# A change to a kernel

A Trainium2 kernel in raw Bass. Each change is traced through the code before it is run; then its result is given, and at the end why.

## The inputs

From the reference program:

~~~python
D_MODEL = 1024
BATCH = 1
SEQ = 128
DEPTH = 2
DEC_BATCH = 1
DEC_SEQ = 512
PAST_LEN = 128
GRID_W = 64
N_MIXERS = 2
N_ATTN_LAYERS = (DEPTH + 1) // 2
N_SSM_LAYERS = DEPTH // 2
N_HEADS = 16
N_KV_HEADS = 4
HEAD_DIM = 64
Q_WIDTH = N_HEADS * HEAD_DIM
KV_WIDTH = N_KV_HEADS * HEAD_DIM
WINDOW = 128
BLOCK = 128
ROPE_BASE = 10000.0
SSM_WIDTH = D_MODEL
SSM_GROUP = 16
N_GROUPS = SSM_WIDTH // SSM_GROUP
STATE = 64
SSM_CHUNK = 128
D_FF = -(-8 * D_MODEL // (3 * 256)) * 256
DN_ALPHA = (2 * DEPTH) ** 0.25
DN_BETA = (8 * DEPTH) ** -0.25
LN_EPS = 1e-5
NEG_INF = -1e30
kernel_name = "hybrid_swa_s5_diffusion_step"
~~~

The reference program's inputs, by name, type and shape:

~~~text
x_prompt: float32 [1, 128, 1024]
x_sample: float32 [1, 512, 1024]
cache_k: float32 [1, 1, 128, 4, 64]
cache_v: float32 [1, 1, 128, 4, 64]
state_ssm_re: float32 [1, 1, 2, 64, 64]
state_ssm_im: float32 [1, 1, 2, 64, 64]
c: float32 [1, 1024]
c_ctx: float32 [1024]
w_ada: float32 [2, 1024, 6144]
b_ada: float32 [2, 6144]
ln_g: float32 [2, 2, 1024]
ln_b: float32 [2, 2, 1024]
w_qkv: float32 [1, 1024, 1536]
w_o: float32 [1, 1024, 1024]
attn_sink: float32 [1, 16]
ssm_w_in: float32 [1, 1024, 1024]
ssm_lam_re: float32 [1, 2, 64, 64]
ssm_lam_im: float32 [1, 2, 64, 64]
ssm_log_dt: float32 [1, 2, 64]
ssm_b_re: float32 [1, 2, 64, 64, 16]
ssm_b_im: float32 [1, 2, 64, 64, 16]
ssm_c_re: float32 [1, 2, 64, 16, 64]
ssm_c_im: float32 [1, 2, 64, 16, 64]
ssm_d: float32 [1, 1024]
ssm_w_glu: float32 [1, 1024, 2048]
ssm_w_out: float32 [1, 1024, 1024]
ffn_w1: float32 [2, 1024, 2816]
ffn_w3: float32 [2, 1024, 2816]
ffn_w2: float32 [2, 2816, 1024]
~~~

## The kernel

This version passes the check below. Parts that the changes do not touch are left out, as marked.

~~~python
from contextlib import ExitStack, nullcontext
import numpy as np
import concourse.bass as bass
from concourse import mybir
ACT = mybir.ActivationFunctionType
ALU = mybir.AluOpType
AXIS_X = mybir.AxisListType.X
F32 = mybir.dt.float32
F32R = mybir.dt.float32r
P = 128
D = 1024
KT = D // P
CTX = 128
LAT = 512
TOK = CTX + LAT
# ... lines 16 to 21 left out
GROUPS = 64
GCH = 16
STATE = 64
# ... lines 25 to 33 left out
MODQ = 6 * KT
PHASES = [(0, 8), (8, 8), (16, 6)]
# ... lines 36 to 42 stand in the diff
BASE, COUNT = {}, {}
_at = 0
for _name, _n in STAGES:
    BASE[_name], COUNT[_name] = _at, _n
# ... lines 47 to 53 left out
PAIRS_BEFORE, _at = {}, 0
for _name, _n in STAGES:
    PAIRS_BEFORE[_name] = _at
# ... lines 57 to 91 left out
def hybrid_step(nc, I, O):
    ctx = ExitStack()
    with ctx:
# ... lines 95 to 99 left out
        def place(name, shape, dt=F32, at=None):
            size = int(np.prod(shape[1:])) * 4
            size = (size + 31) // 32 * 32
            where = top[0] if at is None else at
            t = nc.alloc_sbuf_tensor_at(name, shape, dt, offset=where)
            if at is None:
                top[0] += size
            return t, where + size
# ... lines 108 to 122 left out
        XH = sb("XH", [P, KT, TOK], F32R)
        XL = sb("XL", [P, KT, TOK], F32R)
        AR, AI = sb("AR", [P, 2, GROUPS]), sb("AI", [P, 2, GROUPS])
        H0, FINS = sb("H0", [P, 2, GROUPS]), sb("FINS", [P, 2, GROUPS])
        common_end = top[0]
        HH, e = place("HH", [P, KT, TOK], F32R, at=common_end)
        HL, e = place("HL", [P, KT, TOK], F32R, at=e)
        GT, e = place("GT", [P, 2, TOK], at=e)
        HT, ffn_end = place("HT", [P, 2, TOK], at=e)
        ACC, _e = place("ACC", [P, TOK], at=nc.sbuf_usable_end // 32 * 32 - 4 * TOK)
# ... lines 133 to 145 left out
        S, e = place("S", [P, 8, 4 * P], at=e)
# ... lines 147 to 155 left out
        xh_at = common_end - 4 * 512 - 2 * KT * TOK * 4
        G, e = place("G", [P, 2, 2, 8, 9, GCH], at=xh_at)
# ... lines 158 to 166 stand in the diff
        SIN, e = place("SIN", [GROUPS, P], at=e)
# ... lines 168 to 181 stand in the diff
        POW, e = place("POW", [P, 2, 9, GROUPS], at=e)
        POWB, e = place("POWB", [P, 2, 8, GROUPS], at=e)
        POWC, e = place("POWC", [P, 3, 9, GROUPS], at=e)
        BB, e = place("BB", [P, 2, GROUPS, GCH], at=e)
# ... lines 186 to 192 stand in the diff
        ST, st_end = place("ST", [P, TOK // CHUNK + 2, 2, GROUPS], at=common_end + 4 * KT * TOK)
        UT, _e = place("UT", [P, KT, TOK], at=common_end + 4 * KT * TOK)
        YC, e = place("YC", [NCHUNK, 2, CHUNK, P], at=common_end + 4 * KT * TOK)
        YIN, e = place("YIN", [P, KT, TOK], at=e)
        assert e <= st_end
        BT, _e = place("BT", [P, 2, 8, 2, P], at=st_end)
# ... lines 199 to 209 left out
        OUTN, _e = place("OUTN", [P, 2, D], at=common_end)
        assert e <= nc.sbuf_usable_end, (e, nc.sbuf_usable_end)
        PS = psum("PS", [P, 8, 512])
# ... lines 213 to 221 left out
        psum_free = sem("psum_free")
        silu_done = sem("silu_done")
        hid_hi = sem("hid_hi")
        hid_lo = sem("hid_lo")
# ... lines 226 to 248 left out
        xl_ready = sem("xl_ready")
# ... lines 250 to 255 left out
        (att_t, att_kv, att_qrot, att_s, att_max, att_stat, att_exp, att_p, att_tr, att_pt,
         att_pv, att_oh, att_ol) = [sem("att_" + x) for x in (
             "t", "kv", "qrot", "s", "max", "stat", "exp", "p", "tr", "pt", "pv", "oh", "ol")]
        ATTN_DMAS = 8
        (ssm_in, ssm_a, ssm_v, ssm_t, g_ready, kern_ps, ks_copied, ks_ready, bp_ready, bpv_ready, bt_ps, bt_ready,
         inc_ps, inc_a, inc_v, scan_t, scan_done, ent_a, ent_v, y_ps, y_ready, yt_ps, fin_ps,
         fin_ready, fin_out, gelu_done, gelu_hi, gelu_lo) = [sem("s5_" + x) for x in (
             "in", "a", "v", "t", "g", "kern_ps", "ks_copied", "ks", "bp", "bpv", "bt_ps", "bt",
             "inc_ps", "inc_a", "inc_v", "scan_t", "scan", "ent_a", "ent_v", "y_ps", "y", "yt_ps",
             "fin_ps", "fin", "fin_out", "gelu", "gelu_hi", "gelu_lo")]
        cp_out, bt_out, ks_out = [[sem(f"s5_{x}_out{u}") for u in range(2)] for x in ("cp", "bt", "ks")]
        u_out, u_in = [[sem(f"s5_u_{x}{half}") for half in range(2)] for x in ("out", "in")]
        bt_in = [sem(f"s5_bt_in{u}") for u in range(2)]
        cp_in = [sem(f"s5_cp_in{u}") for u in range(2)]
# ... lines 270 to 277 stand in the diff
                w = I["w_qkv"][0].rearrange("(k p) n -> p k n", p=P)
                if isinstance(i, int) and i == 2:
                    return [(full, w[:, :, D + P * u:D + P * u + P])]
                return [(RAW[:, u, :, HD * h:HD * h + HD], w[:, :, bass.ds(512 * i + 256 * h + HD * u, HD)])
                        for h in range(2)]
            if name == "wo":
                w = I["w_o"][0].rearrange("(b h j d) n -> b h d j n", b=2, h=2, j=4)
                return [(RAW[HD * h:HD * h + HD, u, 4 * b:4 * b + 4, :], w[b, h][:, :, bass.ds(512 * i + P * u, P)])
                        for b in range(2) for h in range(2)]
            if name.startswith("up"):
                layer, ph = int(name[2]), int(name[3])
                w = I["ffn_w1" if u % 2 == 0 else "ffn_w3"][layer].rearrange("(k p) n -> p k n", p=P)
                return [(full, w[:, :, bass.ds(PHASES[ph][0] * P + 256 * i + P * (u // 2), P)])]
            if name.startswith("down"):
                layer, ph = int(name[4]), int(name[5])
# ... lines 293 to 301 left out
        def load_turn(sp, name, i, first=False, after_ada=0):
# ... lines 303 to 315 left out
        def load_ada(sp, first, count, dense=None):
            layer, col = divmod(first, MODQ)
# ... lines 318 to 352 left out
        def pe_stage(pe, name, moving_h, moving_l, kt=KT, ready=None, count=0):
# ... lines 354 to 392 left out
        ADA_PARTS = [(0, 0, 2, 3, 0), (0, 2, 6, 7, 0), (1, 0, 2, 7, P), (1, 2, 6, 7, 0)]
# ... lines 394 to 402 left out
        def pool_ada(part):
            g = nc.gpsimd
            layer, first, end, bank, c0 = ADA_PARTS[part]
            for group in range(GROUPS_IN[part - 1], GROUPS_IN[part]):
                g.wait_ge(rows_read, group + 1)
                at = SLOTS * P * group - MODQ * P * layer
                g.dma_start(M_SCR[layer][:, at:at + SLOTS * P], ROWS[:, group % 2, :]).then_inc(rows_out[group % 2], 16)
# ... lines 410 to 429 left out
        def pe_mods(pe, part):
            layer, first, end, bank, c0 = ADA_PARTS[part]
# ... lines 432 to 435 left out
        def pe_ffn(pe, layer, r):
            for ph, (_first, n) in enumerate(PHASES):
                up, down = f"up{layer}{ph}", f"down{layer}{ph}"
                pe_stage(pe, up, XH, XL, ready=xl_ready, count=r * KT)
                pe_stage(pe, down, HH, HL, n, ready=hid_lo, count=PAIRS_BEFORE[up])
        def pe_norm(pe, q):
            pe.wait_ge(ln_sum, q + 1)
            for h in range(2):
                ins = nc.tensor.matmul(PS[:, h, 0:HALF], MEANW[:, :], ACC[:, HALF * h:HALF * h + HALF],
                                       start=True, stop=True)
            ins.then_inc(ln_mean, 1)
            for k in range(KT):
                pe.wait_ge(ln_sq, KT * q + k + 1)
                for h in range(2):
                    ins = nc.tensor.matmul(PS[:, 2 + h, 0:HALF], MEANW[:, :], SQ[:, k % 2, HALF * h:HALF * h + HALF],
                                           start=(k == 0), stop=(k == KT - 1))
# ... lines 452 to 458 stand in the diff
                    n = base + SLOTS * i + 2 * c
                    nc.scalar.wait_ge(pe_done, n + 1)
                    nc.scalar.activation(by_half(GT[:, c, :]), halves(4 * c), func).then_inc(silu_done, 1)
                    if not last:
                        split_hi(n + SLOTS, 2 * c, ada=ada_before(name))
                        split_hi(n + SLOTS + 1, 2 * c + 1, ada=ada_before(name))
                    nc.scalar.wait_ge(psum_free, n + 2)
                    nc.scalar.activation(HH[:, bass.ds(2 * i + c, 1), :].rearrange("p a t -> p (a t)"),
                                         HT[:, c, :], ACT.Copy).then_inc(hid_hi, 1)
            stage_loop(nc.scalar, name, body)
        def dve_gated(name, pairs_before):
            base = BASE[name]
            def body(i, last):
                for c in range(2):
                    n = base + SLOTS * i + 2 * c
                    pair = pairs_before + 2 * i + c
                    nc.vector.wait_ge(silu_done, pair + 1)
                    nc.vector.wait_ge(pe_done, n + 2)
                    if pairs_before:
                        nc.vector.wait_ge(hid_lo, pair - 1)
                    nc.vector.tensor_tensor(by_half(HT[:, c, :]), halves(4 * c + 2), by_half(GT[:, c, :]),
                                            ALU.mult).then_inc(psum_free, 2)
                    if not last:
                        split_lo(n + SLOTS, 2 * c)
                        split_lo(n + SLOTS + 1, 2 * c + 1)
                    nc.vector.wait_ge(hid_hi, pair + 1)
                    one = bass.ds(2 * i + c, 1)
                    nc.vector.tensor_tensor(HL[:, one, :].rearrange("p a t -> p (a t)"), HT[:, c, :],
                                            HH[:, one, :].rearrange("p a t -> p (a t)").bitcast(F32),
                                            ALU.subtract).then_inc(hid_lo, 1)
            stage_loop(nc.vector, name, body)
        def act_split_only(name):
            base = BASE[name]
            def body(i, last):
                for u in range(SLOTS):
                    if not last:
                        split_hi(base + SLOTS * i + u + SLOTS, u, ada=ada_before(name))
            stage_loop(nc.scalar, name, body)
        def stream_parts(permuted):
            if not permuted:
# ... lines 499 to 505 stand in the diff
            def add_to_sum(k):
                v.wait_ge(psum_free, base + k + 1)
# ... lines 508 to 510 left out
            def body(i, last):
                for u in range(SLOTS):
# ... lines 513 to 524 left out
                    ins.then_inc(psum_free, 1)
# ... lines 526 to 539 left out
        def dve_store(name, dest):
            base = BASE[name]
            def body(i, last):
                for u in range(SLOTS):
                    n = base + SLOTS * i + u
                    nc.vector.wait_ge(pe_done, n + 1)
                    nc.vector.tensor_copy(by_half(dest[:, bass.ds(SLOTS * i + u, 1), :].rearrange("p a t -> p (a t)")),
                                          halves(2 * u)).then_inc(psum_free, 1)
                    if not last:
                        split_lo(n + SLOTS, u)
            stage_loop(nc.vector, name, body)
        def dve_mods(part):
            v = nc.vector
            layer, first, end, bank, c0 = ADA_PARTS[part]
# ... lines 554 to 601 left out
            a.activation(RSTD[:, :], STD[:, :], ACT.Exp, scale=-0.5).then_inc(ln_std, 1)
        def act_norm_shift(q, k):
# ... lines 604 to 610 stand in the diff
            a.activation(dst, src, ACT.Identity, bias=PV2[:, KT * q + k:KT * q + k + 1]).then_inc(ln_x, 1)
        def dve_modulate(r, layer, shift, before):
            v = nc.vector
            def low(k):
                v.wait_ge(xh_ready, KT * r + k + 1)
                v.tensor_tensor(XL[:, k, :], XM[:, k % 2, :], XH[:, k, :].bitcast(F32), ALU.subtract).then_inc(xl_ready, 1)
            for k in range(KT):
                before(k)
                if k >= 2:
                    v.wait_ge(xl_ready, KT * r + k - 1)
# ... lines 621 to 635 left out
        def act_high(r, k):
            a = nc.scalar
            a.wait_ge(xm_ready, KT * r + k + 1)
            a.activation(XH[:, k, :], XM[:, k % 2, :], ACT.Copy).then_inc(xh_ready, 1)
        def dve_norm_modulate(q, r, layer, shift):
            dve_norm(q)
            def before(k):
                if k == 0:
                    dve_norm_scale(q, 0)
                if k < KT - 1:
                    dve_norm_scale(q, k + 1)
                nc.vector.wait_ge(ln_x, KT * q + k + 1)
            dve_modulate(r, layer, shift, before)
        def act_norm_modulate(q, r):
            act_norm(q)
            act_norm_shift(q, 0)
            for k in range(KT):
                if k < KT - 1:
                    act_norm_shift(q, k + 1)
                act_high(r, k)
        qkv_end = BASE["wo"]
        STEPS = [(block, B, h) for block in (None, 0, 1, 2, 3) for B in range(2) for h in range(2)]
# ... lines 658 to 776 left out
        def act_attention():
            a = nc.scalar
            act_exp(0)
            for t, (block, B, h) in enumerate(STEPS):
# ... lines 781 to 792 left out
                a.activation(attended(XH, block, B, slice(HD * h, HD * h + HD)), pv_out(h), ACT.Copy).then_inc(att_oh, 1)
# ... lines 794 to 807 left out
        def pe_attention(pe):
            pe.wait_ge(att_kv, 5)
            pe_scores(pe, 0)
            for t, (block, B, h) in enumerate(STEPS):
# ... lines 812 to 825 left out
                if t >= 2:
                    pe.wait_ge(att_ol, t - 1)
# ... lines 828 to 833 left out
        NB = GROUPS // 8
        FWD, BWD = slice(0, STATE), slice(STATE, P)
        def complex_mult(eng, chn, out_re, out_im, ar, ai, br, bi, t1, t2, minus_bi=None):
            chn.link(eng.tensor_tensor(t1, ar, br, ALU.mult))
            chn.link(eng.tensor_tensor(t2, ai, bi, ALU.mult))
            chn.link(eng.tensor_tensor(out_re, t1, t2, ALU.subtract))
            chn.link(eng.tensor_tensor(t1, ar, bi if minus_bi is None else minus_bi, ALU.mult))
# ... lines 841 to 847 stand in the diff
            sp.dma_start(GM[:, 4], by_group(I["state_ssm_re"][0, 0])).then_inc(ssm_in, 16)
            sp.dma_start(GM[:, 5], by_group(I["state_ssm_im"][0, 0])).then_inc(ssm_in, 16)
            for d in range(2):
                sp.dma_start(LDT[:, d:d + 1], I["ssm_log_dt"][0, d].rearrange("(g a) -> g a", a=1)).then_inc(ssm_in, 16)
            for r, nm in enumerate(("re", "im")):
                for d in range(2):
                    rows = slice(STATE * d, STATE * d + STATE)
                    sp.dma_start(BN[rows, r], I["ssm_b_" + nm][0, d].rearrange("g p m -> p g m")).then_inc(ssm_in, 16)
                    sp.dma_start(CN[:, r, :, d, :], I["ssm_c_" + nm][0, d].rearrange("g n p -> (g n) p")
                                 .rearrange("(T q) p -> q T p", q=P)).then_inc(ssm_in, 16)
# ... lines 858 to 864 stand in the diff
            a.wait_ge(ssm_v, 1)
            a.activation(MAG[:, :], ZR[:, :], ACT.Exp).then_inc(ssm_a, 1)
# ... lines 867 to 872 stand in the diff
                a.wait_ge(ssm_t, 2 + n)
                a.activation(CT[:, n // 2, 4 * (n % 2):4 * (n % 2) + 4, :].rearrange("p a n -> p (a n)"),
                             PS[:, 4 + n, :], ACT.Copy).then_inc(ssm_a, 1)
            a.wait_ge(ssm_v, 4)
            a.activation(POWB[0:64], POW[0:64, :, 0:8, :][:, :, ::-1, :], ACT.Copy).then_inc(ssm_a, 1)
            a.activation(POWB[64:P], POW[64:P, :, 0:8, :], ACT.Copy).then_inc(ssm_a, 1)
            a.activation(POWC[0:64, 0:2], POW[0:64], ACT.Copy).then_inc(ssm_a, 1)
# ... lines 880 to 886 stand in the diff
            v.wait_ge(ssm_in, 16 * SSM_DMAS)
            v.wait_ge(ssm_a, 1)
            dp = lambda t: t[:, :].rearrange("g (d p) -> g d p", d=2)
            dt = LDT[:, :].unsqueeze(2).to_broadcast([GROUPS, 2, STATE])
            tt(dp(ZR), LAM[:, 0], dt, ALU.mult).then_inc(ssm_v, 1)
            chn.link(tt(dp(ZI), LAM[:, 1], dt, ALU.mult))
            chn.link(ts(T1[:, :], ZI[:, :], 1.0 / (2 * np.pi), None, ALU.mult))
# ... lines 894 to 897 left out
            ts(ZI[:, :], ZI[:, :], 3.1415925, -3.1415925, ALU.min, ALU.max).then_inc(ssm_v, 1)
            v.wait_ge(ssm_a, 4)
# ... lines 900 to 908 left out
            chn.link(tt(T2[:, :], T2[:, :], T3[:, :], ALU.add))
            chn.link(v.reciprocal(T2[:, :], T2[:, :]))
            chn.link(tt(gm(2), T1[:, :], lam(0), ALU.mult))
            chn.link(tt(T3[:, :], gm(1), lam(1), ALU.mult))
            chn.link(tt(gm(2), gm(2), T3[:, :], ALU.add))
            chn.link(tt(gm(2), gm(2), T2[:, :], ALU.mult))
            chn.link(tt(gm(3), gm(1), lam(0), ALU.mult))
# ... lines 916 to 921 stand in the diff
            chn.link(v.tensor_copy(POW[:, :, 1, :], AC[:, 0:2, :]))
            for have in (1, 2, 4):
# ... lines 924 to 931 left out
                else:
                    ins.then_inc(ssm_v, 1)
            v.wait_ge(ssm_v, 4)
# ... lines 935 to 937 left out
            chn.link(ts(AI[:, 1, :], POW[:, 1, 8, :], -1.0, None, ALU.mult))
            chn.link(v.tensor_copy(H0[:, :, :], AC[:, 4:6, :]))
            wide = [t[:, 0:1024].rearrange("p (g m) -> p g m", m=GCH) for t in (W1, W2)]
            coef = lambda r: AC[:, 2 + r, :].unsqueeze(2).to_broadcast([P, GROUPS, GCH])
            complex_mult(v, chn, BB[:, 0], BB[:, 1], BN[:, 0], BN[:, 1], coef(0), coef(1), *wide).then_inc(ssm_v, 1)
            v.tensor_tensor(DI[:, :, :], DB[:, :].rearrange("p (g n) -> p g n", n=GCH),
                            IDENT[0:GCH, 0:GCH].unsqueeze(1).to_broadcast([GCH, GROUPS, GCH]), ALU.mult).then_inc(ssm_v, 1)
# ... lines 945 to 950 stand in the diff
                ins = nc.tensor.transpose(PS[:, 0, GROUPS * r:GROUPS * r + GROUPS], GM[:, r].rearrange("g d p -> g (d p)"),
                                          IDENT[0:GROUPS, 0:GROUPS])
            ins.then_inc(ssm_t, 1)
            for n in range(4):
                for T in range(4):
                    ins = nc.tensor.transpose(PS[:, 4 + n, P * T:P * T + P],
                                              CN[:, n // 2, 4 * (n % 2) + T].rearrange("q d p -> q (d p)"), IDENT[:, :])
                ins.then_inc(ssm_t, 1)
# ... lines 959 to 965 left out
        def dve_kernels(T, slot):
            v = nc.vector
            v.wait_ge(ks_copied, 3 * T + 3)
            mid = KS[:, slot, :, 7 * GCH:8 * GCH]
            v_link(v.tensor_tensor(mid, mid, KM[:, slot], ALU.add))
            v.tensor_tensor(mid, mid, DI[:, bass.ds(8 * T, 8), :], ALU.add).then_inc(ks_ready, 1)
        def dve_prep(i, slot, first):
# ... lines 973 to 978 left out
            if not first:
                v.wait_ge(kern_ps, 16 * T - 16)
                v.wait_ge(cp_out[slot], 32 * i)
# ... lines 982 to 987 left out
            complex_mult(v, vchain, *inputs_powers(T, slot, slice(POOL_GROUPS, 8), w(W1, 8, 2), w(W2, 8, 2))).then_inc(bpv_ready, 1)
# ... lines 989 to 991 left out
        def pool_prep(T):
            g = nc.gpsimd
            if T >= 2:
                g.wait_ge(bt_ps, 4 * T - 4)
                g.wait_ge(bp_ready, T)
            complex_mult(g, pchain, *inputs_powers(T, T % 2, slice(0, POOL_GROUPS), Q1[:, :, :, :], Q2[:, :, :, :])).then_inc(bp_ready, 1)
            g.wait_ge(bp_ready, T + 1)
        def store_kernels(T, slot):
            nc.scalar.wait_ge(ks_ready, T + 1)
            nc.scalar.dma_start(K_SCR[bass.ds(8 * T, 8)].rearrange("g m n -> m g n"), KS[:, slot]).then_inc(ks_out[slot], 16)
        def act_prep(i, slot, first):
# ... lines 1003 to 1005 left out
            for d in range(2):
                rows = slice(64 * d, 64 * d + 64)
                a.dma_start(C_SCR[bass.ds(T, 1)][:, rows].rearrange("a p (g n) -> p (a g) n", n=P),
                            G[rows, slot, :, :, 1 - d:9 - d, :].rearrange("p r g k n -> p (r g) (k n)")).then_inc(cp_out[slot], 16)
            a.wait_ge(kern_ps, 16 * T + 16)
            if not first:
                a.wait_ge(ks_out[slot], 16 * i)
            bwd, fwd = [PS[0:GCH, b:b + 2, :].rearrange("m b (g n) -> m (b g) n", n=P) for b in (4, 6)]
            a.activation(KS[:, slot, :, 0:7 * GCH], bwd[:, :, 0:7 * GCH], ACT.Copy).then_inc(ks_copied, 1)
            a.activation(KS[:, slot, :, 7 * GCH:15 * GCH], fwd, ACT.Copy).then_inc(ks_copied, 1)
            a.activation(KM[:, slot], bwd[:, :, 7 * GCH:P], ACT.Copy).then_inc(ks_copied, 1)
            if not first:
                a.wait_ge(bt_out[slot], 16 * i)
            for n in range(4):
                a.wait_ge(bt_ps, 4 * T + n + 1)
                a.activation(BTS[:, slot, 2 * n:2 * n + 2, :, :].rearrange("p g r n -> p (g r n)"), PS[:, n, :], ACT.Copy).then_inc(bt_ready, 1)
            a.wait_ge(bt_ready, 4 * T + 4)
            a.dma_start(B_SCR[bass.ds(T, 1)].rearrange("a p n -> p (a n)"),
                        BTS[:, slot].rearrange("p g r n -> p (g r n)")).then_inc(bt_out[slot], 16)
            if not first or slot:
                store_kernels(T - 1, 1 - slot)
        def pe_prep(i, slot, first):
# ... lines 1028 to 1043 left out
            if not first or slot:
                pe.wait_ge(bt_ready, 4 * T)
# ... lines 1046 to 1050 left out
        def over_batches(eng, body, chn=None, per=0):
            for slot in range(2):
                body(0, slot, True)
            with eng.Fori(1, NB // 2) as i:
                if chn is not None:
                    chn.enter(i - 1, per)
                for slot in range(2):
# ... lines 1058 to 1064 stand in the diff
            return [(FWD, slice(0, CCH), slice(0, CCH)), (FWD, slice(CCH, NCHUNK), slice(CCH + 1, CCH + 1 + LCH)),
                    (BWD, slice(0, CCH), slice(CCH - 1, None, -1)), (BWD, slice(CCH, NCHUNK), slice(CCH + LCH, CCH, -1))]
        def load_u8(eng, half):
            eng.wait_ge(u_out[half], 16 * 4)
            gs = slice(32 * half, 32 * half + 32)
            for t in range(CHUNK):
                eng.dma_start(U8[GCH * t:GCH * t + GCH, gs, :], U_SCR.rearrange("(g c) n -> c g n", c=GCH)
                              [:, gs, NCHUNK * t:NCHUNK * t + NCHUNK]).then_inc(u_in[half], 16)
        def sp_ssm(sp):
            def load_bt(T):
                sp.dma_start(BT[:, T % 2].rearrange("p g r n -> p (g r n)"), B_SCR[T]).then_inc(bt_in[T % 2], 16)
            sp.wait_ge(xl_ready, 3 * KT)
            for T in range(2):
                load_bt(T)
            for m in range(KT):
                sp.wait_ge(psum_free, BASE["win"] + m + 1)
                sp.dma_start(U_SCR[P * m:P * m + P, :], UT[:, m, :]).then_inc(u_out[m // 4], 16)
                if m == 3:
                    load_u8(sp, 0)
            for T in range(2, NB):
                sp.wait_ge(inc_ps, T - 1)
                load_bt(T)
            pool_ada(3)
            sp.wait_ge(fin_ready, 1)
            for r, nm in enumerate(("new_re", "new_im")):
                sp.dma_start(O[nm][0, 0].rearrange("d g p -> g d p"), FIN[:, r, :].rearrange("g (d p) -> g d p", d=2)).then_inc(fin_out, 16)
        def load_outputs_matrices(sp):
            sp.wait_ge(inc_ps, NB)
            for T in range(NB):
# ... lines 1094 to 1096 left out
                for t in range(CHUNK):
                    src = K_SCR[8 * T:8 * T + 8].rearrange("g m n -> m g n")[:, :, GCH * (7 - t):GCH * (7 - t) + P]
                    sp.dma_start(TOEP[GCH * t:GCH * t + GCH, T % 2, :, :], src).then_inc(cp_in[T % 2], 16)
        def pe_ssm(pe):
            pe.wait_ge(psum_free, BASE["win"] + KT)
            for T in range(NB):
                pe.wait_ge(u_in[T // 4], 16 * CHUNK)
                pe.wait_ge(bt_in[T % 2], 16 * (T // 2 + 1))
                if T >= 2:
                    pe.wait_ge(inc_a, 2 * T - 2)
                    pe.wait_ge(inc_v, 2 * T - 2)
# ... lines 1108 to 1141 left out
            pe.wait_ge(y_ready, NB)
# ... lines 1143 to 1145 left out
        def scan_inputs(engine, T, parts, done):
            engine.wait_ge(inc_ps, T + 1)
            for rows, chunks, slots in parts:
                src = PS[rows, 4 * (T % 2):4 * (T % 2) + 4, :].rearrange("p b (g r c) -> p (b g) r c", g=2, r=2)[:, :, :, chunks]
                dst = ST[rows, slots, :, 8 * T:8 * T + 8].rearrange("p c r g -> p g r c")
                if engine is nc.scalar:
                    ins = engine.activation(dst, src, ACT.Copy)
                else:
                    ins = engine.tensor_copy(dst, src)
                ins.then_inc(done, 1)
# ... lines 1156 to 1163 left out
                ins.then_inc(done, 1)
        def act_ssm():
# ... lines 1166 to 1172 stand in the diff
            for T in range(NB):
                entering(a, T, entering_views()[0:2], ent_a)
            a.wait_ge(ent_a, 2 * NB)
            a.wait_ge(ent_v, 2 * NB)
            for T in range(NB + 1):
                if T < NB:
# ... lines 1179 to 1189 left out
            a.wait_ge(y_ps, NB)
            for m in range(KT):
                a.wait_ge(gelu_done, m + 1)
                a.activation(XH[:, m, :], YIN[:, m, :], ACT.Copy).then_inc(gelu_hi, 1)
        def dve_ssm():
            v = nc.vector
            v.wait_ge(u_out[0], 16 * 4)
            v.wait_ge(u_out[1], 16 * 4)
# ... lines 1198 to 1204 stand in the diff
            def run(trips, first, n, count0):
                with loop(v, trips) as i:
                    for u in range(UN):
                        c = count0 + 4 * UN * i + 4 * u
                        s = first + UN * i + u
                        if n == 2:
                            last = both[:, :, bass.ds(s - 1, 1), :].rearrange("p a s (r g) -> p (a s) r g", r=2)
                            now = both[:, :, bass.ds(s, 1), :].rearrange("p a s (r g) -> p (a s) r g", r=2)
                        else:
                            last, now = ST[:, bass.ds(s - 1, 1)], ST[:, bass.ds(s, 1)]
# ... lines 1215 to 1218 left out
                        v.tensor_tensor(t1, last, ar, ALU.mult).then_inc(scan_t, 1)
                        v.tensor_tensor(t2[:, :, ::-1, :], last, ai, ALU.mult).then_inc(scan_t, 1)
# ... lines 1221 to 1233 left out
            for m in range(KT):
                v.wait_ge(gelu_hi, m + 1)
                v.tensor_tensor(XL[:, m, :], YIN[:, m, :], XH[:, m, :].bitcast(F32), ALU.subtract).then_inc(gelu_lo, 1)
# ... lines 1237 to 1250 left out
        def pe_out(pe, q):
            pe.wait_ge(ln_x, KT * q + KT)
            for b in range(5):
                if b >= 4:
                    pe.wait_ge(out_a, b - 3)
                    pe.wait_ge(out_v, b - 3)
                for k in range(KT):
                    ins = nc.tensor.transpose(PS[:, 2 * (b % 4) + k // 4, P * (k % 4):P * (k % 4) + P],
                                              X[:, k, P * b:P * b + P], IDENT[:, :])
                    if k % 4 == 3:
                        ins.then_inc(out_t, 1)
# ... lines 1262 to 1299 left out
        def _(a):
# ... lines 1301 to 1303 left out
            for n in range(4):
                a.dma_start(MASK[:, n, :], I["k_masks"][n]).then_inc(attn_in, 16)
            a.dma_start(ROPE[:, 0, :], I["k_rope"][0]).then_inc(attn_in, 16)
            a.dma_start(ROPE[:, 1, :], I["k_rope"][1]).then_inc(attn_in, 16)
            a.dma_start(CK[:, :], I["cache_k"][0, 0].rearrange("s h d -> s (h d)")).then_inc(attn_in, 16)
            a.dma_start(CV[:, :], I["cache_v"][0, 0].rearrange("s h d -> s (h d)")).then_inc(attn_in, 16)
            a.dma_start(SINK[:, :], I["attn_sink"][0:1, :].to_broadcast([P, HEADS])).then_inc(sink_in, 16)
# ... lines 1311 to 1314 left out
            a.activation(SC[:, :, :].rearrange("p k s -> p s k"), PV2[:, 32:48].rearrange("p (s k) -> p s k", s=2), ACT.Silu).then_inc(silu_c, 1)
            for k in range(KT):
                a.wait_ge(x_t, k + 1)
                a.activation(X[:, k, :], PSF[:, XBANK(k) * 512:XBANK(k) * 512 + TOK], ACT.Copy).then_inc(x_ready, 1)
# ... lines 1319 to 1324 left out
            act_split_only("qkv")
            act_attention_start()
            act_attention()
            act_split_only("wo")
# ... lines 1329 to 1350 stand in the diff
            act_out(a)
        @block.vector
        def _(v):
            nc.vector.memset(MEANW[:, :], 1.0 / D).then_inc(memset_done, 1)
# ... lines 1355 to 1366 left out
            dve_residual("wo", 0, 2)
            dve_norm_modulate(0, 1, 0, 3)
# ... lines 1369 to 1393 stand in the diff
            dve_out(v)
        @block.gpsimd
        def _(g):
            g.wait_ge(att_kv, 4)
            g.dma_start(O["new_k"][0, 0].rearrange("s h d -> s (h d)"), KN[:, :]).then_inc(kv_out, 16)
# ... lines 1399 to 1413 stand in the diff
            pe.wait_ge(const_in, 16)
# ... lines 1415 to 1433 left out
            pe.wait_ge(att_ol, len(STEPS))
# ... lines 1435 to 1454 stand in the diff
    import concourse.bacc as bacc
# ... lines 1456 to 1465 left out
~~~

## The check

Each version is built for the chip and then run in the instruction-level simulator with its race detector on. The run must end, and the outputs must be finite and agree with the reference within bounds. A version can fail by a data race, a semaphore race, a deadlock, NaN or inf, wrong values, a read of memory that it has not written, or a refusal by the build. The simulator fills memory that was never written with NaN and refuses most reads of bytes that still belong to an earlier tile.

## Change 1, to the kernel above

~~~diff
--- before.py
+++ after.py
@@ -36,7 +36,6 @@
 STAGES = [("qkv", 12), ("wo", 8)]
 for _ph, (_f0, _n) in enumerate(PHASES):
     STAGES += [(f"up0{_ph}", 2 * _n), (f"down0{_ph}", 8)]
-LAYERS = 2
 STAGES += [("win", 8), ("glu", 16), ("wout", 8)]
 for _ph, (_f0, _n) in enumerate(PHASES):
     STAGES += [(f"up1{_ph}", 2 * _n), (f"down1{_ph}", 8)]
@@ -158,9 +157,12 @@
         BTS, e = place("BTS", [P, 2, 8, 2, P], at=e)
         BBS, e = place("BBS", [P, 2, 2, 8, GCH], at=e)
         assert e <= common_end - 4 * 512
-        LAM, e = place("LAM", [GROUPS, 2, 2, STATE], at=common_end)
-        GM, e = place("GM", [GROUPS, 6, 2, STATE], at=e)
-        LDT, e = place("LDT", [GROUPS, 2], at=e)
+        Q1, e = place("Q1", [P, 8, 6, GCH], at=e)
+        assert e <= common_end - 4 * 512
+        acc_at = nc.sbuf_usable_end // 32 * 32 - 4 * TOK
+        early = acc_at - 4 * (4 * GROUPS * GCH) - 12320 // 32 * 32
+        assert early >= ffn_end
+        LAM, e = place("LAM", [GROUPS, 2, 2, STATE], at=early)
         ZR, e = place("ZR", [GROUPS, P], at=e)
         ZI, e = place("ZI", [GROUPS, P], at=e)
         MAG, e = place("MAG", [GROUPS, P], at=e)
@@ -168,14 +170,16 @@
         SINH, e = place("SINH", [GROUPS, P], at=e)
         T1, e = place("T1", [GROUPS, P], at=e)
         T2, e = place("T2", [GROUPS, P], at=e)
-        T3, e = place("T3", [GROUPS, P], at=e)
-        DB, small_end = place("DB", [GCH, D], at=e)
+        T3, scratch_end = place("T3", [GROUPS, P], at=e)
+        GM, e = place("GM", [GROUPS, 6, 2, STATE], at=scratch_end)
+        LDT, e = place("LDT", [GROUPS, 2], at=e)
+        DB, e = place("DB", [GCH, D], at=e)
+        BN, e = place("BN", [P, 2, GROUPS, GCH], at=e)
+        CN, _e = place("CN", [P, 2, KT, 2, STATE], at=e)
+        BP, e = place("BP", [P, 2, 2, 8, P], at=e - 4 * 2 * GROUPS * GCH)
+        assert e <= acc_at
         KS, e = place("KS", [GCH, 2, 8, 15 * GCH], at=common_end)
         KM, e = place("KM", [GCH, 2, 8, GCH], at=e)
-        BN, e = place("BN", [P, 2, GROUPS, GCH], at=max(e, small_end))
-        CN, e = place("CN", [P, 2, KT, 2, STATE], at=e)
-        BP, e = place("BP", [P, 2, 2, 8, P], at=e - 4 * 2 * 2 * 8 * P)
-        Q1, e = place("Q1", [P, 8, 6, GCH], at=e)
         Q2, e = place("Q2", [P, 8, 6, GCH], at=e)
         AC, e = place("AC", [P, 6, GROUPS], at=e)
         CT, e = place("CT", [P, 2, KT, P], at=e)
@@ -186,7 +190,7 @@
         DI, e = place("DI", [GCH, GROUPS, GCH], at=e)
         W1, e = place("W1", [P, 9 * P], at=e)
         W2, e = place("W2", [P, 9 * P], at=e)
-        assert e <= nc.sbuf_usable_end
+        assert e <= scratch_end, (e, scratch_end)
         SSM_DMAS = 15
         ENT, e = place("ENT", [P, 2, GROUPS, NCHUNK], at=xh_at)
         U8, e = place("U8", [P, GROUPS, NCHUNK], at=common_end)
@@ -270,8 +274,6 @@
         pchain = Chain(nc.gpsimd, pool_chain)
         def loop(eng, trips):
             return eng.Fori(0, trips) if trips > 1 else nullcontext(0)
-        def w_view(name, layer=0):
-            return I[name][layer]
         def panel_parts(name, i, u):
             full = RAW[:, u, :, :]
             if name == "qkv":
@@ -452,7 +454,7 @@
                 ins.then_inc(ln_sqsum, 1)
         vchain = Chain(nc.vector, dve_chain)
         v_link = vchain.link
-        def act_gated(name, func, pairs_before):
+        def act_gated(name, func):
             base = BASE[name]
             def body(i, last):
                 for c in range(2):
@@ -499,7 +501,7 @@
                 return [(0, 0, slice(0, CTX), slice(0, CTX)), (1, 0, slice(CTX, HALF), slice(CTX, HALF)),
                         (1, 1, slice(0, HALF), slice(HALF, TOK))]
             return [(s, h, cs, h) for h in range(2) for s, cs in ((0, slice(0, CCH)), (1, slice(CCH, NCHUNK)))]
-        norm_after = [BASE["wo"] + 8, BASE["down02"] + 8, BASE.get("wout", 0) + 8, BASE.get("down12", 0) + 8]
+        norm_after = [BASE["wo"] + 8, BASE["down02"] + 8, BASE["wout"] + 8, BASE["down12"] + 8]
         def dve_residual(name, layer, gate):
             base = BASE[name]
             v = nc.vector
@@ -604,7 +606,7 @@
             a = nc.scalar
             a.wait_ge(ln_y, KT * q + k + 1)
             src, dst = YT[:, k % 2, :], X[:, k, :]
-            if q == 1 and LAYERS == 2:
+            if q == 1:
                 src, dst = src.rearrange("p (c t) -> p t c", t=CHUNK), perm_view(dst)
             if q == 3:
                 src, dst = perm_view(src), dst.rearrange("p (c t) -> p t c", t=CHUNK)
@@ -841,7 +843,7 @@
             chn.link(eng.tensor_tensor(t2, ai, br, ALU.mult))
             return eng.tensor_tensor(out_im, t1, t2, ALU.add if minus_bi is None else ALU.subtract)
         def sp_ssm_start(sp):
-            sp.wait_ge(psum_free, BASE["win"])
+            sp.wait_ge(att_ol, len(STEPS))
             by_group = lambda a: a.rearrange("d g p -> g d p")
             sp.dma_start(LAM[:, 0], by_group(I["ssm_lam_re"][0])).then_inc(ssm_in, 16)
             sp.dma_start(LAM[:, 1], by_group(I["ssm_lam_im"][0])).then_inc(ssm_in, 16)
@@ -858,7 +860,7 @@
             sp.dma_start(DB[:, :], I["ssm_d"][0:1, :].to_broadcast([GCH, D])).then_inc(ssm_in, 16)
         TWO_PI = (6.28125, 0.0019350051879882812, 3.0199161e-07)
         ROUND = 12582912.0
-        def act_ssm_start():
+        def act_discretise():
             a = nc.scalar
             a.wait_ge(ssm_in, 16 * SSM_DMAS)
             a.activation(LDT[:, :], LDT[:, :], ACT.Exp).then_inc(ssm_a, 1)
@@ -867,6 +869,8 @@
             a.wait_ge(ssm_v, 2)
             a.activation(SINH[:, :], ZI[:, :], ACT.Sin, scale=0.5).then_inc(ssm_a, 1)
             a.activation(SIN[:, :], ZI[:, :], ACT.Sin).then_inc(ssm_a, 1)
+        def act_ssm_start():
+            a = nc.scalar
             a.wait_ge(ssm_t, 1)
             a.activation(AC[:, :, :], PS[:, 0, 0:6 * GROUPS].rearrange("p (a g) -> p a g", g=GROUPS), ACT.Copy).then_inc(ssm_a, 1)
             for n in range(4):
@@ -880,7 +884,7 @@
             a.activation(POWC[0:64, 2], POW[0:64, 1], ACT.Copy, scale=-1.0).then_inc(ssm_a, 1)
             a.activation(POWC[64:P, 0:2], POW[64:P][:, :, ::-1, :], ACT.Copy).then_inc(ssm_a, 1)
             a.activation(POWC[64:P, 2], POW[64:P, 1][:, ::-1, :], ACT.Copy, scale=-1.0).then_inc(ssm_a, 1)
-        def dve_ssm_start():
+        def dve_discretise():
             v = nc.vector
             chn = vchain
             tt, ts = v.tensor_tensor, v.tensor_scalar
@@ -916,6 +920,9 @@
             chn.link(tt(T3[:, :], T1[:, :], lam(1), ALU.mult))
             chn.link(tt(gm(3), gm(3), T3[:, :], ALU.subtract))
             tt(gm(3), gm(3), T2[:, :], ALU.mult).then_inc(ssm_v, 1)
+        def dve_ssm_start():
+            v = nc.vector
+            chn, ts = vchain, nc.vector.tensor_scalar
             v.wait_ge(ssm_a, 5)
             chn.link(v.memset(POW[:, 0, 0, :], 1.0))
             chn.link(v.memset(POW[:, 1, 0, :], 0.0))
@@ -945,6 +952,7 @@
             v.wait_ge(ssm_v, 6)
             v.wait_ge(ssm_a, 15)
         def pe_ssm_start(pe):
+            pe.wait_ge(psum_free, BASE["win"])
             pe.wait_ge(ssm_in, 16 * SSM_DMAS)
             pe.wait_ge(ssm_v, 3)
             for r in range(6):
@@ -1058,7 +1066,7 @@
                     body(i, slot, False)
                 if chn is not None:
                     chn.leave(NB // 2 - 1)
-        def scan_views(T, r_major=False):
+        def scan_views():
             return [(FWD, slice(0, CCH), slice(1, 1 + CCH)), (FWD, slice(CCH, NCHUNK), slice(CCH + 2, CCH + 2 + LCH)),
                     (BWD, slice(0, CCH), slice(CCH, 0, -1)), (BWD, slice(CCH, NCHUNK), slice(CCH + 1 + LCH, CCH + 1, -1))]
         def entering_views():
@@ -1166,7 +1174,7 @@
             a = nc.scalar
             load_u8(a, 1)
             for T in range(NB):
-                scan_inputs(a, T, scan_views(T)[0:2], inc_a)
+                scan_inputs(a, T, scan_views()[0:2], inc_a)
             for group in range(GROUPS_IN[2], GROUPS_IN[3]):
                 act_rows(group, 7)
             a.wait_ge(scan_done, 1)
@@ -1198,7 +1206,7 @@
             v_link(v.memset(ST[:, 0, :, :], 0.0))
             v_link(v.tensor_copy(ST[:, CCH + 1, :, :], H0[:, :, :]))
             for T in range(NB):
-                scan_inputs(v, T, scan_views(T)[2:4], inc_v)
+                scan_inputs(v, T, scan_views()[2:4], inc_v)
             v.wait_ge(inc_a, 2 * NB)
             v.wait_ge(inc_v, 2 * NB)
             both = ST[:, 0:2 * (CCH + 1)].rearrange("p (a s) r g -> p a s (r g)", s=CCH + 1)
@@ -1329,22 +1337,23 @@
             a.wait_ge(kv_out, 32)
             act_norm_modulate(0, 1)
             for ph in range(3):
-                act_gated(f"up0{ph}", ACT.Silu, 0)
+                act_gated(f"up0{ph}", ACT.Silu)
                 act_split_only(f"down0{ph}")
-            if LAYERS == 2:
-                act_ssm_start()
-                over_batches(a, act_prep)
-                store_kernels(NB - 1, 1)
-                act_norm_modulate(1, 2)
-                act_split_only("win")
-                act_ssm()
-                act_gated("glu", ACT.Sigmoid, 0)
-                act_split_only("wout")
-                act_norm_modulate(2, 3)
-                for ph in range(3):
-                    act_gated(f"up1{ph}", ACT.Silu, 0)
-                    act_split_only(f"down1{ph}")
-            last = 2 * LAYERS - 1
+                if ph == 1:
+                    act_discretise()
+            act_ssm_start()
+            over_batches(a, act_prep)
+            store_kernels(NB - 1, 1)
+            act_norm_modulate(1, 2)
+            act_split_only("win")
+            act_ssm()
+            act_gated("glu", ACT.Sigmoid)
+            act_split_only("wout")
+            act_norm_modulate(2, 3)
+            for ph in range(3):
+                act_gated(f"up1{ph}", ACT.Silu)
+                act_split_only(f"down1{ph}")
+            last = 3
             act_norm(last)
             for k in range(KT):
                 act_norm_shift(last, k)
@@ -1369,25 +1378,26 @@
             for ph in range(3):
                 dve_gated(f"up0{ph}", PAIRS_BEFORE[f"up0{ph}"])
                 dve_residual(f"down0{ph}", 0, 5)
-            if LAYERS == 2:
-                dve_ssm_start()
-                over_batches(v, dve_prep, vchain, 22)
-                dve_kernels(NB - 1, 1)
-                for u in range(2):
-                    v.wait_ge(cp_out[u], 16 * NB)
-                    v.wait_ge(bt_out[u], 8 * NB)
-                    v.wait_ge(ks_out[u], 8 * NB)
-                dve_norm_modulate(1, 2, 1, 0)
-                dve_store("win", UT)
-                dve_ssm()
-                dve_gated("glu", PAIRS_BEFORE["glu"])
-                v.wait_ge(fin_out, 32)
-                dve_residual("wout", 1, 2)
-                dve_norm_modulate(2, 3, 1, 3)
-                for ph in range(3):
-                    dve_gated(f"up1{ph}", PAIRS_BEFORE[f"up1{ph}"])
-                    dve_residual(f"down1{ph}", 1, 5)
-            last = 2 * LAYERS - 1
+                if ph == 1:
+                    dve_discretise()
+            dve_ssm_start()
+            over_batches(v, dve_prep, vchain, 22)
+            dve_kernels(NB - 1, 1)
+            for u in range(2):
+                v.wait_ge(cp_out[u], 16 * NB)
+                v.wait_ge(bt_out[u], 8 * NB)
+                v.wait_ge(ks_out[u], 8 * NB)
+            dve_norm_modulate(1, 2, 1, 0)
+            dve_store("win", UT)
+            dve_ssm()
+            dve_gated("glu", PAIRS_BEFORE["glu"])
+            v.wait_ge(fin_out, 32)
+            dve_residual("wout", 1, 2)
+            dve_norm_modulate(2, 3, 1, 3)
+            for ph in range(3):
+                dve_gated(f"up1{ph}", PAIRS_BEFORE[f"up1{ph}"])
+                dve_residual(f"down1{ph}", 1, 5)
+            last = 3
             dve_norm(last)
             for k in range(KT):
                 dve_norm_scale(last, k)
@@ -1399,15 +1409,14 @@
             g.dma_start(O["new_v"][0, 0].rearrange("s h d -> s (h d)"), VN[:, 0, :]).then_inc(kv_out, 16)
             pool_ada(1)
             pool_ada(2)
-            if LAYERS == 2:
-                sp_ssm_start(g)
-                g.wait_ge(ssm_v, 5)
-                g.wait_ge(ssm_a, 11)
-                g.wait_ge(ssm_t, 5)
-                for T in range(NB):
-                    pool_prep(T)
-                sp_ssm(g)
-                g.wait_ge(fin_out, 32)
+            sp_ssm_start(g)
+            g.wait_ge(ssm_v, 5)
+            g.wait_ge(ssm_a, 11)
+            g.wait_ge(ssm_t, 5)
+            for T in range(NB):
+                pool_prep(T)
+            sp_ssm(g)
+            g.wait_ge(fin_out, 32)
         @block.tensor
         def _(pe):
             pe.wait_ge(small_in, 96)
@@ -1435,20 +1444,19 @@
             pe_stage(pe, "wo", XH, XL, ready=xl_ready)
             pe_norm(pe, 0)
             pe_ffn(pe, 0, 1)
-            if LAYERS == 2:
-                pe_ssm_start(pe)
-                for T in range(NB):
-                    pe_prep(T // 2, T % 2, T < 2)
-                pe.wait_ge(bt_ready, 4 * NB)
-                pe_norm(pe, 1)
-                pe_stage(pe, "win", XH, XL, ready=xl_ready, count=2 * KT)
-                pe_ssm(pe)
-                pe_stage(pe, "glu", XH, XL, ready=gelu_lo)
-                pe_stage(pe, "wout", HH, HL, ready=hid_lo, count=PAIRS_BEFORE["glu"])
-                pe_norm(pe, 2)
-                pe_ffn(pe, 1, 3)
-            pe_norm(pe, 2 * LAYERS - 1)
-            pe_out(pe, 2 * LAYERS - 1)
+            pe_ssm_start(pe)
+            for T in range(NB):
+                pe_prep(T // 2, T % 2, T < 2)
+            pe.wait_ge(bt_ready, 4 * NB)
+            pe_norm(pe, 1)
+            pe_stage(pe, "win", XH, XL, ready=xl_ready, count=2 * KT)
+            pe_ssm(pe)
+            pe_stage(pe, "glu", XH, XL, ready=gelu_lo)
+            pe_stage(pe, "wout", HH, HL, ready=hid_lo, count=PAIRS_BEFORE["glu"])
+            pe_norm(pe, 2)
+            pe_ffn(pe, 1, 3)
+            pe_norm(pe, 3)
+            pe_out(pe, 3)
 OUTPUTS = {"y_prompt": (1, CTX, D), "y_sample": (1, LAT, D), "new_k": (1, 1, CTX, KV_HEADS, HD),
            "new_v": (1, 1, CTX, KV_HEADS, HD), "new_re": (1, 1, 2, GROUPS, STATE), "new_im": (1, 1, 2, GROUPS, STATE)}
 def kernel(**inputs):
~~~

### Trace

1. Hunks in order.
 - `LAYERS` is deleted.
 - `Q1` moves behind `BBS` in the XH/XL area. `LAM`, `ZR`..`T3`, `GM`, `LDT`, `DB`, `BN`, `CN`, `BP` move to `early`, below `ACC`. `KS`, `KM`, `Q2`, `AC`..`W2` are repacked from `common_end`.
 - `w_view` and the unused parameters go; `norm_after` and `if q == 1` are simplified.
 - `sp_ssm_start` waits `att_ol` instead of `psum_free`.
 - `act_ssm_start` and `dve_ssm_start` are each split, with a `discretise` half run after `ph == 1`.
 - `pe_ssm_start` gains the `psum_free` wait.
 - The four engine blocks lose `if LAYERS == 2`.

2. Bytes of the early block. `LAM` is 1024; the eight buffers `ZR, ZI, MAG, SIN, SINH, T1, T2, T3` are 512 each, 4096 in all. So `scratch_end = early + 5120`. Then `GM` 3072, `LDT` 32 (padded), `DB` 4096: 12320, exactly the constant. `BN` therefore starts at `acc_at - 16384`; `BN` and `CN` are 8192 each and end at `acc_at`. `CN` returns into `_e`, so `e` is still the end of `BN`, and `e - 4*2*GROUPS*GCH` is the start of `BN`. `BP`, 2*2*8*128*4 = 16384, covers BN and CN and ends at `acc_at`. The assert holds with equality.

3. `Q1` in the XH/XL area: `G` 18432, `BTS` 16384, `BBS` 2048, `Q1` 3072 make 39936. The limit is 40960, since `xh_at = common_end - 2048 - 40960`. It fits. Its bytes 36864..39936 fall in XL, rows k = 6 and 7.

4. Repacked area from `common_end`: KS 15360, KM 1024, Q2 3072, AC 1536, CT 8192, POW 4608, POWB 4096, POWC 6912, BB 8192, DI 4096, W1 and W2 4608 each: 66304. The assert needs `common_end + 66304 <= acc_at - 28704 + 5120`, that is usable space of about 92448 bytes above `common_end`. The old last assert proved 85760. The difference is 6688 bytes, and `common_end` comes from left-out lines, so the total cannot be formed. `early >= ffn_end` (common_end + 51200) is weaker than that. The prep space is guarded by asserts but not proved here.

5. Does Pool write `Q1` while PE still reads XL? Pool waits `g.wait_ge(ssm_t, 5)`. `ssm_t` is 1 after the six GM transposes and 5 after the four CN groups, all issued on PE after `pe_ffn(pe, 0, 1)`. The Trainium skill's TensorE page says matmuls start and complete in program order, so XL reads are over. At the other end, XL is rewritten by `dve_norm_modulate(1, 2, ...)`, after DVE waits `bt_out[u]` at `8 * NB` = 64. That DMA follows `bt_ready`, then `bt_ps`, made from BP. The lines that make PE wait for `bp_ready` are left out, but Pool itself recycles BP by `bt_ps` and signals it by `bp_ready`, whose increment sits on the last Q1 reader. No new exposure appears relative to G and BTS beside it.

6. Early DMAs: what do they overwrite? `sp.wait_ge(att_ol, len(STEPS))` is 20. The last `att_ol` follows the last `att_oh`, which follows the last P·V product, so scores, probabilities, masks and caches have been read. FFN buffers end at `ffn_end <= early`; `ACC` begins at `acc_at`. Norm and modulation buffers are allocated in left-out lines.

7. Remaining reader not covered by `att_ol`: the two `kv_out` DMAs reading `KN` and `VN`. They are issued earlier on the same Pool queue, but the Trainium skill's DMA page says the same queue does not order two DMAs. Formerly the `psum_free` wait implied ACT's `a.wait_ge(kv_out, 32)`; now it does not. Would the new bytes overlap KN or VN? Their placements are in left-out lines. ACT's wait sits ahead of the FFN, whose HH/HL/GT/HT occupy common_end..+51200, while `early` is at least +61184. That does not prove where KN and VN lie. The question stays a risk only.

8. Can Pool arrive too late and block ACT? `act_discretise` waits `ssm_in` at 240: 2 LAM, 2 state, 2 LDT, 4 BN, 4 CN, 1 DB = 15 DMAs. Pool must first finish `pool_ada(2)`, waiting `rows_read`. The visible `act_rows` call covers only `GROUPS_IN[2]` onward; earlier ones are not in the printed stage code between `wo` and `ph == 1`, so they lie in left-out lines ahead of the FFN. Nothing printed makes group 2 depend on a later ACT instruction.

9. Handshake by values. ACT: LDT Exp gives `ssm_a` 1; DVE waits 1, writes ZR, `ssm_v` 1; ACT writes MAG, 2; DVE finishes ZI, `ssm_v` 2; ACT writes SINH 3 and SIN 4; DVE waits 4 and ends with `gm(3)`, `ssm_v` 3. Both halves sit after `down01`. DVE reaches its half after PE finishes down01, whose splits ACT has already issued. PE may run ahead into up02 until a split is missing, and ACT resumes when DVE answers. There is no cycle.

10. `pe_ssm_start` now waits `psum_free` at `BASE["win"]`, then `ssm_in`, then `ssm_v` 3. The transposes use banks 0 and 4 to 7; all earlier PSUM readers have been counted. ACT writes AC (common_end + 19456, over HH/HL) only after `ssm_t` 1, so HL reads by down02 are done. DVE writes POW after `ssm_a` 5, later in the same chain. DVE reaches it after its own residual.

11. W1/W2 may lie over LAM..T3. Their first write is in `dve_ssm_start` after `ssm_a` 5; that count depends on PE's `ssm_v` 3, the final op reading T2. ACT's reads of ZR and ZI ended at `ssm_a` 4. GM, LDT and DB lie above `scratch_end`, beyond W2.

12. BP over BN and CN: Pool waits `ssm_v` 5 (BB made, BN read) and `ssm_t` 5 (CN read). DVE waits `ssm_a` 15, which includes the CT copies. Later BT loads wait `xl_ready` 3*KT, reached only after DVE's `cp_out`, `bt_out`, `ks_out` waits. Old scratch is dead by then.

13. Names. `dve_ssm_start` redefines `v`, `chn`, `ts`; its printed lines use exactly these and `complex_mult`. `gm`, `lam`, `dp`, `dt` remain in the first half. Printed calls of `act_gated` and `scan_views` match the new signatures. `LAYERS`, `w_view` and `small_end` have no printed use left.

14. Weighing. No printed line gives a certain fault. The riskiest new access is the early load below `ACC` during the FFN; `att_ol` at 20 and `early >= ffn_end` close it for the visible buffers. First residual risk: a race with the KN/VN store if those buffers lie high. Second: a space assert. The forecast is that it runs to the end with the right values.

Verdict before the run: it passes the check (chance of passing: 70 in 100).

### Result

The version passed the check.

## Why change 1 passed

A near version failed with a data race:

~~~text
PsumBankConflict: PSUM bank conflict (core 0): PE WRITE(PS) and the earlier DVE READ(PS) both use PSUM bank 0, partitions 0-31, and nothing orders them: the earlier instruction is DVE instruction #751 and engine PE is only synchronized with DVE instructions through #749.
[cut]
~~~

From that version to this one (the hunks that bear on the fault; 12 others are left out):

~~~diff
--- before.py
+++ after.py
@@ -956,4 +953,5 @@
             v.wait_ge(ssm_a, 15)
         def pe_ssm_start(pe):
+            pe.wait_ge(psum_free, BASE["win"])
             pe.wait_ge(ssm_in, 16 * SSM_DMAS)
             pe.wait_ge(ssm_v, 3)
~~~

The change was most likely to break at PE's entry to the state-space part. In the kernel before the change, `sp_ssm_start` held its loads behind `psum_free` at `BASE["win"]`. DVE signalled `ssm_v` 3 only after `dve_residual("down02", ...)`. PE's waits on `ssm_in` and `ssm_v` therefore implied that layer 0's PSUM reads were over.

The change starts the loads at `att_ol` and runs `dve_discretise()` after `ph == 1`, so both waits can be met while DVE still reads down02's results. Without the added `psum_free` wait, PE would have only `pe_stage`'s own ordering. The near version lacked `pe.wait_ge(psum_free, BASE["win"])`, and its message names PE writing bank 0 against DVE instruction #751, with PE synchronized through #749. Likely the pair is the first `GM` transpose into `PS[:, 0, ...]` and a down02 residual read; the message does not name the source lines.

`BASE["win"]` is 20 + 24 + 24 + 20 = 88, one `psum_free` per panel, so the restored wait requires every earlier panel to be released. The message supplies the deciding rule: the two accesses must be ordered. The Trainium skill's PSUM page agrees that TensorE writing and VectorE reading one bank and quadrant together is a collision. The near version on a chip: not run.

The trace in hindsight. The forecast was right. Step 10 decided it: it takes the `psum_free` wait at `BASE["win"]`, places the transposes in "banks 0 and 4 to 7" and closes them with the counted readers. It does not say that moving the loads and `ssm_v` 3 earlier had removed the older protection, and step 14 ranks a different access as riskiest. 

Steps 4, 6, 7 and 8 rested partly on left-out lines. The pass settles step 4's space asserts and, for this simulated run, step 7's doubt: no race over `KN` and `VN` was reported, so the passing version does not show that second fault.

To carry over. When loads and a setup phase move ahead of a stage, list what their old position implied for engines that wait on them. Here PE's `ssm_in` and `ssm_v` waits stopped implying free PSUM banks, and a direct `psum_free` wait had to replace that.
